# A change to a kernel

A Trainium2 kernel in raw Bass. Each change is traced through the code before it is run; then its result is given, and at the end why.

## The inputs

From the reference program:

~~~python
D_MODEL = 1024
BATCH = 1
SEQ = 256
DEPTH = 2
HEAD_DIM = 64
GRID_W = 64
Q_BLOCK = 128
EPS = 1e-6
NEG_BIG = -1e30
F_MIN = 1e-6
A_HEADS = 6
A_KV_HEADS = 2
ROPE_THETA = 10000.0
B_HEADS = 4
B_KEY_DIM = 64
B_CHUNK = 64
C_HEADS = 6
C_KV_HEADS = 2
C_BRANCHES = ((128, 1), (512, 4), (2048, 16))
D_FF = 2816
CONV_W = 3
A_W = A_HEADS * HEAD_DIM
B_W = B_HEADS * HEAD_DIM
B_K = B_HEADS * B_KEY_DIM
C_W = C_HEADS * HEAD_DIM
MIX_W = A_W + B_W + C_W
SPLITS = (A_W, A_KV_HEADS * HEAD_DIM, A_KV_HEADS * HEAD_DIM,
          B_K, B_K, B_K, B_W, B_W,
          C_W, C_KV_HEADS * HEAD_DIM, C_KV_HEADS * HEAD_DIM)
IN_W = sum(SPLITS)
CONV_CH = 512
CONV_K = 3
FOX_HEADS = 8
FOX_WIDTH = FOX_HEADS * HEAD_DIM
EVEN_IN = 3 * CONV_CH + 3 * FOX_WIDTH + FOX_HEADS
NSA_GROUPS = 4
NSA_HPG = 4
NSA_HEADS = NSA_GROUPS * NSA_HPG
NSA_WIDTH = NSA_HEADS * HEAD_DIM
NSA_KV = NSA_GROUPS * HEAD_DIM
CMP_LEN = 32
CMP_STRIDE = 16
SLC_LEN = 64
SLC_TOPN = 16
WINDOW = 512
SLC_QCHUNK = 16
def setup_inputs(seed=0):
    out = dict(first_inputs(seed))
    for name, value in second_inputs(seed + 1).items():
        if name != "x":
            out[name + "_2"] = value
    return out
def setup_inputs(seed=0):
    import zlib
    import numpy as np
    out = dict(_drawn_inputs(seed))
    spreads = {}
    factors = {'norm_g': 4.089,
     'a_q_norm': 8.0,
     'a_k_norm': 8.0,
     'b_out_norm': 8.0,
     'c_q_norm': 8.0,
     'c_k_norm': 8.0,
     'conv_b': 5.767,
     'ada_b_2': 5.015,
     'norm_g_2': 2.739,
     'even_q_g_2': 56.248,
     'even_k_g_2': 56.525,
     'odd_b_gate_2': 64.0,
     'odd_q_g_2': 47.817,
     'odd_k_g_2': 43.206,
     'odd_cmp_pos_2': 50.295,
     'rel_table_2': 26.28,
     'even_b_f_2': 30.912,
     'odd_cmp_w1_2': 3.312,
     'odd_cmp_w2_2': 2.738,
     'peer_w_q_2': 3.102,
     'peer_keys_2': 3.149,
     'peer_u_2': 3.807,
     'peer_v_2': 3.122}
    for name, (base, spread) in spreads.items():
        noise = np.random.default_rng([zlib.crc32(name.encode()), seed]).standard_normal(out[name].shape)
        drawn = base * np.exp(spread * noise) if base else spread * noise
        out[name] = jnp.asarray(drawn.astype(out[name].dtype))
    for name, factor in factors.items():
        out[name] = (out[name] * factor).astype(out[name].dtype)
    return out
~~~

## The kernel

This version passes the check below. Parts that the changes do not touch are left out, as marked.

~~~python
import math
from contextlib import ExitStack
import numpy as np
import concourse.bass as bass
from concourse import mybir
F32 = mybir.dt.float32
BF16 = mybir.dt.bfloat16
U32 = mybir.dt.uint32
ALU = mybir.AluOpType
ACT = mybir.ActivationFunctionType
AX = mybir.AxisListType
P = 128
D = 1024
T = 256
HD = 64
DC = D // P
TT = T // P
# ... lines 18 to 31 left out
PH, NK, TOPK = 8, 128, 16
# ... lines 33 to 39 left out
B_PEER = (B_FOX + U_FOX + U_PQ, B_FOX + U_FOX + U_PQ + 2 * NK + U_NSA + U_PQ)
B_NSA = B_PEER[0] + 2 * NK
FOX_ORDER = (6, 7, 8, 9, 12, 0, 1, 2, 3, 4, 5, 10, 11)
NSA_ORDER = (0, 1, 2, "w1", 3, 4, 5, 6, 7, 8, 10, 9)
NG = NK // RING
PAIRS = 64
HB = PH // 2
# ... lines 47 to 142 left out
def heads(w, hs):
    return np.concatenate([w[:, h * HD:(h + 1) * HD] for h in hs], 1)
def lay_out(x):
    A = np.asarray
# ... lines 147 to 193 left out
    for l in range(DEPTH):
# ... lines 195 to 198 left out
        tiles += [heads(bq, (h, h)) for h in range(4)]
        tiles += [heads(aq, (p, p + 3)) for p in range(3)] + [ak]
        tiles += [heads(cq, (p, p + 3)) for p in range(3)] + [ck]
# ... lines 202 to 228 left out
    jobs |= {k: [tile_unit(heads(w[:, :1024], pr)) for pr in pairs[2 * k - 4:2 * k - 2]] for k in range(2, 6)}
# ... lines 230 to 247 left out
    keys = np.zeros((DEPTH, P, 2, NK), f32)
# ... lines 249 to 251 left out
    u = g["peer_u_2"].reshape(DEPTH, NK, NK, DC, P)
    out["peer_u"] = np.ascontiguousarray(u.transpose(0, 2, 4, 3, 1)).reshape(DEPTH, NK, P, UNIT)
    v = g["peer_v_2"].reshape(DEPTH, NK, NK, D)
    out["peer_v"] = np.ascontiguousarray(v.transpose(0, 2, 1, 3))
    rows = np.empty((DEPTH, NK, NK, 2, D), f32)
    rows[:, :, :, 0] = g["peer_u_2"].reshape(DEPTH, NK, NK, D).transpose(0, 2, 1, 3)
    rows[:, :, :, 1] = out["peer_v"]
    out["peer_rows"] = rows.reshape(DEPTH * NK * NK, 2 * D)
    return out
def build(nc, io, out):
    ctx = ExitStack()
    with ctx:
        sb = lambda name, shape, dt=F32: ctx.enter_context(nc.sbuf_tensor(name, shape, dt))
        sems = {}
        def sem(name):
            if name not in sems:
                sems[name] = ctx.enter_context(nc.semaphore(name))
            return sems[name]
# ... lines 270 to 374 left out
        acts = arena[:, 0:NK * ND].rearrange("p (j t) -> p j t", t=ND)
        acts_g = arena[:, 0:NK * ND].rearrange("p (g k t) -> p g k t", k=RING, t=ND)
        rows = arena[:, NK * ND:NK * ND + ROWS * 2 * D].rearrange("p (b x) -> p b x", b=ROWS)
        tail = NK * ND + ROWS * 2 * D
# ... lines 379 to 383 left out
        top[0] = NK // 2 * ND
        qP = place(PH, T)
        sP = place(TT, PH, 2, NK)
        wk = place(2, NK)
# ... lines 388 to 396 left out
        assert top[0] <= NK * ND
        gsum = sb("gsum", [P, TT, PH])
        chT = sb("chT", [P, 5, ND])
        keysb = sb("keysb", [P, 2 * NK])
# ... lines 401 to 406 left out
        eid = keysb[:, 0:NR].bitcast(U32)
        row_gate = keysb[:, NR:2 * NR]
        dist = [b[:, 0:2 * P].bitcast(BF16).rearrange("p (t x) -> p t x", t=4) for b in (std, rstd)]
        HALF = NK // 2
        PARTS = 3
        extra_b = extra[:, :].bitcast(BF16)
        hot_r = extra_b[:, 0:8 * P].rearrange("p (b t x) -> p b t x", b=2, t=4)
        hot_c = extra_b[:, 8 * P:8 * P + 8 * PARTS * HALF].rearrange("p (b t s x) -> p b t s x", b=2, t=4, s=PARTS)
        staged = extra[0:NS, 0:D]
        tokens_in = lambda p, i: (sem(f"xn_in{i}"), 16 * (P // SETS[i][1]) * (p + 1))
        row_act = extra[:, 1280:1280 + NR]
        part_b = extra_b[:, 3072:3072 + ND]
        lev = [ctx.enter_context(nc.psum_tensor(f"lev{i}", [P, 1024], F32)) for i in range(2)]
        four = ctx.enter_context(nc.psum_tensor("banks", [P, 2048], F32))
        banks = [four[:, 512 * i:512 * (i + 1)] for i in range(4)]
        gate_banks = [[lev[k][:, :] for k in range(2)], [four[:, 1024 * k:1024 * (k + 1)] for k in range(2)]]
        S = lambda u: lev[u % 2][:, :].rearrange("p (h k) -> p h k", h=2)[:, :, 0:T]
        job = {}
        NATT = 12
        def plan(name, n, first=0):
            for i in range(first, first + n):
                job[name + (i,)] = len(job)
        def plan_attention(name, n, units=1, beside={}):
            for step in range(n + 4):
                for other in beside.get(step, ()):
                    plan(other, 1)
                if 0 <= step - 3 < n:
                    plan(("pt", *name), 1, step - 3)
                if 0 <= step - 4 < n and (step - 4) % units == 0:
                    plan(name, 1, (step - 4) // units)
        def plan_halves(o):
            for t in range(TT):
# ... lines 439 to 447 stand in the diff
        for l in range(DEPTH):
            if l == 0:
                plan(("norm", 0), 1)
            plan(("in", l), 7)
            plan(("statA", l), 2)
            plan(("in", l), 2, 7)
            plan(("statC", l), 2)
            plan(("rot", l), 2)
            plan(("in", l), 2, 9)
            plan_attention(("att", l), NATT, 1, {2: [("ob", l)], NATT: [("statB", l)]})
            plan(("out", l), 3)
            plan_halves(2 * l + 1)
            plan(("up", l), FC)
            plan(("down", l), 3)
            plan_halves(2 * l + 2)
        for k in FOX_ORDER:
            plan(("fin",), 1, k)
            if k == 0:
                plan(("statF",), 4)
        plan_attention(("attF",), 8)
        plan(("foxout",), 3)
        plan_halves(5)
        plan_keys(0)
        plan(("norm", 6), 1)
        beside = {3: [("kc", 1, 0), ("vc", 2, 0)], 4: [("statK", 1, 0)], 6: [("statN", 4, 0)], 8: [("statN", 2, 4)],
                  10: [("cs", 2, 0)], 9: [("ct", 1, 0)]}
        for k in NSA_ORDER:
            plan(("cmp",) if k == "w1" else ("nin",), 2 if k == "w1" else 1, 0 if k == "w1" else k)
            for name, n, first in beside.get(k, ()):
                plan((name,), n, first)
        plan_attention(("attN",), 32, 2)
        plan(("nsaout",), 3)
        plan_halves(7)
        plan_keys(1)
        bank_of = lambda *j: banks[job[j] % 4]
        filled = lambda *j: (sem(f"filled{job[j] % 4}"), job[j] // 4 + 1)
        freed = lambda *j: (sem(f"freed{job[j] % 4}"), job[j] // 4 + 1)
        PTb = lambda *j: bank_of("pt", *j)[:, :].rearrange("p (h c q) -> p h c q", h=2, c=2)
# ... lines 486 to 536 left out
        half_of = lambda t: slice(t * P, (t + 1) * P)
# ... lines 538 to 541 left out
        def counter(eng, chain):
            n = {}
            def seq(ins, signal=chain, value=None):
                if value is None:
                    n[signal] = n.get(signal, 0) + 1
                    ins.then_inc(sem(signal), 1)
                    eng.wait_ge(sem(signal), n[signal])
                else:
                    ins.then_inc(signal, 1)
                    eng.wait_ge(signal, value)
            return seq
        @ex.sync
        def _(sp):
# ... lines 555 to 559 left out
            def load_ada(k):
                for _ in range(min(k, EARLY - ada_n[0])):
# ... lines 562 to 564 left out
                    elif n >= 16:
# ... lines 566 to 580 left out
            for l in range(DEPTH):
                turns = iter(ADA_TURNS[l][1:])
                for k in range(0 if l else RING, U_LAYER):
# ... lines 584 to 595 left out
                    elif at - U_UP in (8, 13, 18):
# ... lines 597 to 599 left out
            def load_experts(p):
                for side in range(2):
                    base = B_PEER[p] + side * NK
                    groups = io[("peer_u", "peer_v")[side]][p].rearrange("(g k) p n -> g k p n", k=RING)
# ... lines 604 to 609 left out
            sp.dma_start(keysb[:, :], io["small"][:, 2 * P:4 * P]).then_inc(sem("keys_in"), 16)
# ... lines 611 to 616 left out
            for k in range(U_NSA + U_PQ):
                load_unit(io["stream_nsa"][k], B_NSA + k)
                if k == 6:
                    sp.wait_ge(sem("sums_y"), 1)
                    sp.dma_start(bias.rearrange("p h k -> p (h k)"), io["rel"]).then_inc(sem("rel_in"), 16)
                    sp.dma_start(keysb[:, :], io["small"][:, 4 * P:6 * P]).then_inc(sem("keys_in"), 16)
# ... lines 623 to 628 left out
        def _(pe):
            state = {"unit": -1, "pending": 0, "held": 0}
            def mm(o, lhsT, rhs, start=True, stop=True, signal=None, **kw):
                ins = nc.tensor.matmul(o, lhsT, rhs, start=start, stop=stop, **kw)
                if signal is not None:
                    ins.then_inc(signal, 1)
                elif state["pending"]:
                    ins.then_inc(sem("units_used"), 1)
                    state["pending"] -= 1
            def next_unit(hold=False):
                if hold:
                    state["held"] += 1
                elif state["unit"] >= 0:
# ... lines 642 to 647 left out
            def open_job(*j):
                if job[j] >= 4:
                    pe.wait_ge(freed(*j)[0], freed(*j)[1] - 1)
                return bank_of(*j)
            def norm_stat(o):
                b = open_job("norm", o, 0)
                for c in range(DC):
                    if c % 2 == 0:
                        pe.wait_ge(sem("sq_ready"), 4 * o + c // 2 + 1)
                    mm(b[:, 0:T], ones, sq[:, c], c == 0, c == DC - 1, filled("norm", o, 0)[0] if c == DC - 1 else None)
            def norm_part(o, t, chunks):
                b = open_job("norm", o, t) if 0 in chunks else bank_of("norm", o, t)
                for c in chunks:
                    if t == 0 and c == 6:
                        pe.wait_ge(sem("sq_half"), HALVED.index(o) + 1)
                    elif c % 2 == 0:
                        pe.wait_ge(sem("sq_ready"), 4 * o + c // 2 + 1)
                    mm(b[:, 0:P], ones, sq[:, c, half_of(t)], c == 0, c == DC - 1,
                       None if c < DC - 1 else filled("norm", o, t)[0])
            def last_tiles(o, src):
                w = [next_unit(), next_unit(hold=True)]
                for t in range(TT):
                    b = open_job("half", o, t)
                    for k in range(2):
                        for c in range(DC):
                            mm(b[:, k * P:(k + 1) * P], w[k][:, c], src[:, c, half_of(t)], c == 0, c == DC - 1,
# ... lines 674 to 677 left out
            def first_tiles(j, o):
                n = HALVED.index(o)
                b = open_job(*j)
                w = [next_unit(), next_unit(hold=True)]
                for t in range(TT):
                    for k in range(2):
                        for c in range(DC):
                            if k == 0:
                                pe.wait_ge(*((sem("h_ready"), DC * o + c + 1) if t else (sem("h_half"), DC * n + c + 1)))
                            mm(b[:, k * T + t * P:k * T + (t + 1) * P], w[k][:, c], hT[:, c, half_of(t)], c == 0, c == DC - 1,
# ... lines 688 to 690 left out
            def tile_T(b, k, src, signal, first=False, h0=0, before={}, order=range(DC)):
                w = next_unit()
                for i, c in enumerate(order):
                    for sv in before.get(c, ()):
                        pe.wait_ge(*sv)
                    if first:
                        pe.wait_ge(sem("h_ready"), h0 + c + 1)
                    mm(b[:, k * T:(k + 1) * T], w[:, c], src[:, c], i == 0, i == DC - 1,
                       signal if i == DC - 1 else None)
            def tile_nat(b, k, signal):
                w = next_unit()
                for t in range(TT):
                    for c in range(DC):
                        last = t == TT - 1 and c == DC - 1
                        mm(b[:, k * T + t * P:k * T + (t + 1) * P], hT[:, c, t * P:(t + 1) * P], w[:, c],
                           c == 0, c == DC - 1, signal if last else None)
            def stat(name, l, n, ready, value, src=sq):
                pe.wait_ge(sem(ready), value)
                for i in range(n):
                    b = open_job(name, l, i)
                    mm(b[:, :], blk, src[:, 2 * i:2 * i + 2], signal=filled(name, l, i)[0])
            def start_tiles():
                b = [open_job("in", 0, k) for k in range(4)]
                pe.wait_ge(sem("zero_set"), 1)
                for bank in b:
                    mm(bank[:, :], zero[:, :], xT[:, 0:2])
# ... lines 717 to 729 left out
            def level(l, k):
# ... lines 731 to 740 left out
                side = slice(0, HD) if k == 6 else slice(HD, P) if k == 7 else slice(0, P)
                out_ = lev[g % 2][:, :].rearrange("p (h t q) -> p h t q", h=4, t=TT)
                for h in range(4):
                    for t in range(TT):
                        s = 1 - t if k == 0 else t
                        mm(out_[:, h, t], kk[side, h, s * P:(s + 1) * P], qq[side, h, t * P:(t + 1) * P],
                           signal=sem("lev_filled") if h == 3 and t == 1 else None)
            def attention(name, us, u0, beside={}):
                n, jobs = len(us), 0
                for step in range(n + 4):
                    if step in beside:
                        beside[step]()
                    if step < n:
# ... lines 754 to 758 left out
                        for hh in range(2):
                            side = slice(hh * HD, (hh + 1) * HD)
                            mm(S(u)[:, hh, 0:nk], un.q[side], un.keys[side, 0:nk], stop=not f,
                               signal=sem("scores_filled") if hh and not f else None)
                        for hh in range(2 if f else 0):
                            mm(S(u)[:, hh, 0:nk], sel8[:, un.forget[hh]], cum[:, 0:nk], start=False,
                               signal=sem("scores_filled") if hh else None)
                    if 0 <= step - 3 < n:
# ... lines 767 to 770 left out
                        open_job(*turned)
# ... lines 772 to 776 left out
                    if 0 <= step - 4 < n:
# ... lines 778 to 780 left out
                        if un.first:
                            j = (*name, jobs)
                            jobs += 1
                            ob = open_job(*j)
                        if un.pre is not None:
                            mm(ob[:, 0:P], un.pre[0], un.pre[1], True, False)
                        for c in range(nc_):
                            for hh in range(2):
                                side = slice(hh * HD, (hh + 1) * HD)
                                end = hh and c == nc_ - 1
                                mm(ob[side, 0:P], un.v[:, c, side], pt[:, u % 2, hh, c],
# ... lines 792 to 794 left out
            for l in range(DEPTH):
# ... lines 796 to 799 left out
                for k in range(4 if l else 0):
# ... lines 801 to 803 left out
                    b = open_job("in", l, k)
                    tile_T(b, 0, hT, None, first=k == 0)
                    tile_T(b, 1, hT, filled("in", l, k)[0])
                for k in range(4, 11):
                    b = open_job("in", l, k)
# ... lines 809 to 822 left out
                    if k == 8:
                        stat("statC", l, 2, "sqC", l + 1)
                        pe.wait_ge(sem("normA"), l + 1)
                        for i in range(2):
                            b = open_job("rot", l, i)
                            mm(b[:, :], rot, rawA[:, 2 * i:2 * i + 2], signal=filled("rot", l, i)[0])
# ... lines 829 to 833 left out
                def outputs_B():
                    b = open_job("ob", l, 0)
                    for cc in range(2):
                        for t in range(TT):
                            for dd, (s, at) in enumerate(((1 - t, ATo), (t, ATd))):
                                for k in range(2):
                                    side = slice(k * HD, (k + 1) * HD)
                                    mm(b[side, cc * T + t * P:cc * T + (t + 1) * P], vB[:, s, cc, side], at[:, 2 * cc + k, t],
# ... lines 842 to 847 left out
                for k in range(3):
                    b = open_job("out", l, k)
# ... lines 850 to 853 left out
                for k in range(1, FC):
                    b = open_job("up", l, k)
# ... lines 856 to 858 left out
                for k in range(3):
                    b = open_job("down", l, k)
                    for j in range(2):
                        for c in range(FC):
                            at = (2 * k + j) * FC + c
                            if at % 8 == 0:
                                w = next_unit()
                            if k == 0 and j == 0:
                                pe.wait_ge(sem("z_ready"), l * FC + c + 1)
                            mm(b[:, j * T:(j + 1) * T], w[:, at % 8], zT[:, c], c == 0, c == FC - 1,
                               filled("down", l, k)[0] if j and c == FC - 1 else None)
                o = 2 * l + 2
                halves = [open_job("half", o, t) for t in range(TT)]
                for c in range(FC):
                    at = 6 * FC + c
                    if at % 8 == 0:
                        w = next_unit()
                    for t in range(TT):
                        mm(halves[t][:, 0:P], w[:, at % 8], zT[:, c, half_of(t)], c == 0, c == FC - 1)
                blocks = []
                for t in range(TT):
                    for c in range(FC):
                        at = 7 * FC + c
                        if t == 0:
                            if at % 8 == 0:
                                w = next_unit(hold=True)
                            blocks.append(w[:, at % 8])
                        mm(halves[t][:, P:2 * P], blocks[c], zT[:, c, half_of(t)], c == 0, c == FC - 1,
                           filled("half", o, t)[0] if c == FC - 1 else None)
                        if t and c == 7:
                            norm_part(o, 0, (6, 7))
# ... lines 890 to 911 stand in the diff
                base = B_PEER[p]
                for k in range(4):
                    pe.wait_ge(*freed("ps", p, 4 + k))
                for c in range(DC):
                    ins = nc.tensor.transpose(lev[0][0:NS, c * P:(c + 1) * P], hT[:, c, 0:NS], ident)
                ins.then_inc(sem("xn_filled"), 1)
                def gates_of(half, g, k):
                    q = (2 * p + half) * GATES + k
                    pe.wait_ge(sem("hot_rows"), g * (2 * GPG) + (q + 1))
                    pe.wait_ge(sem("hot_cols"), g * (2 * GPG) + (q + 1))
                    pe.wait_ge(sem("gates_used"), g * (2 * GPG) + (q + 1))
                    for t in range(4):
                        for i in range(PARTS):
                            ins = nc.tensor.matmul(gate_banks[half][k % 2][:, t * 256:t * 256 + HALF], hot_r[:, k % 2, t],
                                                   hot_c[:, k % 2, t, i], start=i == 0, stop=i == PARTS - 1)
                    ins.then_inc(sem("gates_filled"), 1)
                gate_at = {k * RING // GPG: k for k in range(2 * GPG)}
                def inputs(g0, g1, gates, beside={}):
                    n = 2 if gates else 1
                    with pe.Fori(0, (g1 - g0) // n) as g:
                        for k in range(n * RING):
                            u = base + g0 * RING + k
                            if k in beside:
                                beside[k]()
                            if gates and k in gate_at:
                                gates_of(0, g, gate_at[k])
                            pe.wait_ge(sem(f"unit_in{u % RING}"), g * (16 * n) + 16 * (u // RING + 1))
                            if k % 2 == 0:
# ... lines 940 to 947 left out
                def rows_of(b):
# ... lines 949 to 951 left out
                    for i, (t0, n) in enumerate(SETS):
                        w = HB * TOPK * n // P
                        for g in range(P // n):
                            h0 = HB * b + g * w // TOPK
                            mm_(lev[1][g * n:(g + 1) * n, 512 * i + P * b:512 * i + P * b + 3 * w].rearrange("p (o k) -> p o k", o=3),
                                ident[:, t0:t0 + n], chosen[:, 0, :, h0:h0 + w // TOPK].rearrange("p o h r -> p o (h r)"),
# ... lines 958 to 977 left out
                base2 = B_PEER[p] + NK
# ... lines 979 to 1006 left out
                state["unit"] += 2 * NK
                state["pending"] = 0
            def mm_(o, lhsT, rhs, signal=None):
                ins = nc.tensor.matmul(o, lhsT, rhs, start=True, stop=True)
                if signal is not None:
                    ins.then_inc(signal, 1)
            first_tiles(("fin", FOX_ORDER[0]), 4)
            for k in FOX_ORDER[1:]:
                b = open_job("fin", k)
# ... lines 1016 to 1018 left out
                elif k == 12:
# ... lines 1020 to 1023 left out
                if k == 0:
                    pe.wait_ge(sem("sqF"), 1)
                    for i in range(4):
                        b = open_job("statF", i)
                        mm(b[:, :], blk, sq[:, 2 * i:2 * i + 2], signal=filled("statF", i)[0])
# ... lines 1029 to 1033 left out
            for k in range(3):
                b = open_job("foxout", k)
# ... lines 1036 to 1041 left out
            def compress():
                pe.wait_ge(sem("pos_ready"), 1)
                for kv in range(2):
                    bm = open_job("cmp", kv)
                    pe.wait_ge(*freed("nin", kv))
                    for l in range(CMP_LEN):
# ... lines 1048 to 1052 left out
                        mm(bm[:, 0:9 * N_CMP], w[:, l % 8], x.unsqueeze(1).broadcast_to([P, 3, 3, N_CMP]), l == 0, last,
                           filled("cmp", kv)[0] if last else None)
            def compressed():
                pe.wait_ge(sem("w2_in"), 16)
                pe.wait_ge(sem("hid_ready"), 1)
                b = open_job("kc", 0)
                mm(b[:, 0:2 * N_CMP], w2bd[:, 0], hid[:, 0], signal=filled("kc", 0)[0])
                pe.wait_ge(sem("hidrep_ready"), 1)
                for c in range(2):
                    b = open_job("vc", c)
                    mm(b[:, 0:P], hidrep[:, c].rearrange("p h n -> p (h n)"), w2bd[:, 1], signal=filled("vc", c)[0])
            def stat_of_compressed():
                pe.wait_ge(sem("kcsq_ready"), 1)
                b = open_job("statK", 0)
                mm(b[:, 0:2 * N_CMP], blk, kcsq, signal=filled("statK", 0)[0])
            def stats(i0, i1, ready):
                pe.wait_ge(sem("sqN"), ready)
                for i in range(i0, i1):
                    b = open_job("statN", i)
                    mm(b[:, :], blk, sq[:, 2 * (i - i0):2 * (i - i0) + 2], signal=filled("statN", i)[0])
            def compressed_scores():
                pe.wait_ge(sem("kzc_ready"), 1)
                pe.wait_ge(sem("q_ready"), 1)
                for t in range(TT):
                    b = open_job("cs", t)
                    for c in range(8):
                        for hh in range(2):
                            i = 2 * c + hh
                            mm(b[:, i * 16:i * 16 + N_CMP], rawQ[:, c, t * P:(t + 1) * P], kzc[:, hh, c // 4],
                               signal=filled("cs", t)[0] if i == 15 else None)
            def compressed_probabilities():
                b = open_job("ct", 0)
                for t in range(TT):
                    pe.wait_ge(sem("pcs_ready"), t + 1)
                    for c in range(2):
                        mm(b[:, (2 * t + c) * P:(2 * t + c + 1) * P], pcs[:, t, 8 * c:8 * c + 8].rearrange("p h n -> p (h n)"),
                           ident, signal=filled("ct", 0)[0] if t and c else None)
            for k in NSA_ORDER:
# ... lines 1091 to 1093 left out
                b = open_job("nin", k)
# ... lines 1095 to 1097 left out
                elif k == 10:
                    tile_nat(b, 0, filled("nin", k)[0])
                else:
                    tile_T(b, 0, hT, None, first=k == 0, h0=48)
# ... lines 1102 to 1104 left out
                elif k == 4:
                    stat_of_compressed()
                elif k == 6:
                    stats(0, 4, 1)
                elif k == 8:
                    stats(4, 6, 2)
                elif k == 10:
# ... lines 1112 to 1119 left out
            for k in range(3):
                b = open_job("nsaout", k)
# ... lines 1122 to 1127 left out
        def _(act):
            seq = counter(act, "act_chain")
            A = nc.scalar.activation
            def wait(*sv):
                act.wait_ge(*sv)
            def norm(o):
                A(tiny[:, :], epsc[:, :], ACT.Sqrt).then_inc(sem("act_free"), 1)
                l, w = o // 2, o % 2
                def square(k, of, signal):
                    A(sq[:, 2 * k:2 * k + 2, of], xT[:, 2 * k:2 * k + 2, of], ACT.Square).then_inc(sem(signal), 1)
                def root(t, of):
                    wait(*filled("norm", o, t))
                    b = bank_of("norm", o, t)
                    A(std[:, of], b[:, 0:of.stop - of.start], ACT.Sqrt, bias=epsc[:, :], scale=1.0 / D)\
                        .then_inc(freed("norm", o, t)[0], 1)
                def shift(c, of, signal):
                    A(hT[:, c, of], hT[:, c, of], ACT.Identity, bias=mod[:, l, 3 * w, c:c + 1]).then_inc(sem(signal), 1)
# ... lines 1145 to 1165 left out
                square(3, half_of(0), "sq_half")
                root(0, half_of(0))
                for c in range(DC):
                    wait(sem("half_scaled"), 8 * n + c + 1)
                    shift(c, half_of(0), "h_half")
                    if c == 1:
                        wait(sem("x_ready"), 4 * (o - 1) + 4)
                        square(3, half_of(1), "sq_ready")
                root(1, half_of(1))
                for c in range(DC):
                    wait(sem("h_scaled"), 8 * o + c + 1)
                    shift(c, half_of(1), "h_ready")
            def values(v, b, signal):
                A(v, b[:, :].rearrange("p (i t c) -> p i t c", i=2, t=TT), ACT.Copy).then_inc(signal, 1)
            def drain(dst, *j):
                wait(*filled(*j))
                A(dst, bank_of(*j)[:, :], ACT.Copy).then_inc(freed(*j)[0], 1)
            def roots(dst, name, l, n):
                for i in range(n):
                    wait(*filled(name, l, i))
                    A(dst[:, 2 * i:2 * i + 2], bank_of(name, l, i)[:, :].rearrange("p (a t) -> p a t", a=2), ACT.Sqrt,
# ... lines 1187 to 1203 left out
            def attention(name, us, u0, beside={}):
# ... lines 1205 to 1209 left out
                        ends.append(filled(*name, jobs))
                        jobs += 1
                    else:
                        mids += 1
                        ends.append((sem("pv_mid"), mids))
                for step in range(n + 3):
                    if step in beside:
                        beside[step]()
                    if step < n:
                        u, nk = u0 + step, keys_of(us[step])
                        if not biased[u]:
                            wait(sem("max_ready"), u + 1 - sum(biased[:u]))
                        if step >= 4:
                            wait(*filled("pt", *name, step - 4))
                        for hh in range(2):
                            if biased[u]:
                                wait(sem("scores_read"), 2 * sum(biased[:u]) + hh + 1)
                                A(pr[:, u % 4, hh, 0:nk], sc[:, u % 2, hh, 0:nk], ACT.Exp, bias=nmax[:, u % 4, hh:hh + 1], scale=-1.0,
                                  accum_out=sums[:, u % 4, hh:hh + 1]).then_inc(sem("exp_ready"), 1)
                            else:
                                A(pr[:, u % 4, hh, 0:nk], S(u)[:, hh, 0:nk], ACT.Exp, bias=nmax[:, u % 4, hh:hh + 1],
                                  accum_out=sums[:, u % 4, hh:hh + 1]).then_inc(sem("exp_ready"), 1)
                    if 0 <= step - 3 < n:
                        u = u0 + step - 3
                        nc_ = keys_of(us[step - 3]) // P
                        wait(*filled("pt", *name, step - 3))
                        if step - 3 >= 2:
                            wait(*ends[step - 5])
# ... lines 1238 to 1255 stand in the diff
                    act.sem_inc(sem("act_freed"), 4)
                def exp_of(t, b):
                    wait(sem("gate_diff"), p * 4 + 2 * t + b + 1)
                    g = chosen[:, t, 2, HB * b:HB * (b + 1)]
                    A(g, g, ACT.Exp).then_inc(sem("gate_exp"), 1)
                exp_of(0, 0)
                wait(sem("xn_filled"), p + 1)
                for k in range(2):
                    A(staged[:, 512 * k:512 * (k + 1)], lev[0][0:NS, 512 * k:512 * (k + 1)], ACT.Copy).then_inc(sem("xn_staged"), 1)
                wait(sem("xn_staged"), 2 * (p + 1))
                for i, (t0, n) in enumerate(SETS):
                    for at in range(0, P, n):
                        act.dma_start(xn[i][at:at + n], staged[t0:t0 + n]).then_inc(sem(f"xn_in{i}"), 16)
                def gelu_of(g, k):
                    act.wait_ge(sem("act_filled"), (p * NG + g) * 4 + k + 1)
                    A(acts_g[:, g, 2 * k:2 * k + 2], banks[k][:, 0:2 * ND].rearrange("p (a t) -> p a t", a=2),
                      ACT.Gelu_apprx_tanh).then_inc(sem("act_freed"), 1)
                def weights(k0, k1):
                    for k in range(k0, k1):
                        n = p * NR + k
                        a = row_act[:, k:k + 1]
                        wait(sem("dotted"), n + 1)
                        A(a, a, ACT.Gelu_apprx_tanh).then_inc(sem("row_gelu"), 1)
                        wait(sem("row_gelu"), n + 1)
                        A(a, a, ACT.Copy, scale=row_gate[:, k:k + 1]).then_inc(sem("weighted"), 1)
                def hot_rows_of(step):
                    n = 2 * p * GATES + step
                    q = step % GATES
# ... lines 1284 to 1290 left out
                def choices():
                    for t in range(TT):
# ... lines 1293 to 1295 left out
                        A(chT[:, 0, at], src[:, 0, of], ACT.Copy, scale=-1.0).then_inc(sem("act_free"), 1)
                        A(chT[:, 1:3, at], src[:, 1:3, of], ACT.Copy).then_inc(sem("chosen_T"), 1)
# ... lines 1298 to 1325 left out
            for l in range(DEPTH):
# ... lines 1327 to 1339 left out
                for k in range(4, 11):
# ... lines 1341 to 1344 left out
                    elif k < 8:
                        drain(rawC[:, 2 * (k - 6):2 * (k - 6) + 2], "in", l, k)
                    elif k == 8:
                        wait(*filled("in", l, k))
                        values(vAC, bank_of("in", l, k), freed("in", l, k)[0])
                    elif k == 9:
                        wait(*filled("in", l, k))
                        values(vB.rearrange("p t i c -> p i t c"), bank_of("in", l, k), freed("in", l, k)[0])
                    else:
                        wait(*filled("in", l, k))
                        A(gB, bank_of("in", l, k)[:, :].rearrange("p (a t) -> p a t", a=2), ACT.Copy)\
# ... lines 1356 to 1371 left out
                def outputs_B():
                    wait(*filled("ob", l, 0))
                    ob = bank_of("ob", l, 0)[:, :].rearrange("p (a t) -> p a t", a=2)
                    seq(A(oB, ob, ACT.Copy))
# ... lines 1376 to 1378 left out
                def finish_B():
                    A(rsq[:, 0:2], bank_of("statB", l, 0)[:, :].rearrange("p (a t) -> p a t", a=2), ACT.Sqrt,
# ... lines 1381 to 1390 left out
                for k in range(FC):
# ... lines 1392 to 1395 left out
                    for hh in range(2):
                        n = hh * FC + k
                        A(cv[:, g % 4, hh], bank_of("up", l, k)[:, hh * T:(hh + 1) * T], ACT.Identity,
# ... lines 1399 to 1412 left out
            for k in FOX_ORDER:
                b = bank_of("fin", k)
                if k not in (4, 5, 12):
                    wait(*filled("fin", k))
                if k < 2:
                    A(cbT[:, 2 * k:2 * k + 2], pair(b), ACT.Copy).then_inc(freed("fin", k)[0], 1)
                elif k < 4:
                    A(prod[:, 2 * k - 4:2 * k - 2], pair(b), ACT.Copy).then_inc(freed("fin", k)[0], 1)
                elif 6 <= k < 10:
                    A(rawF[:, 2 * k - 12:2 * k - 10], pair(b), ACT.Copy).then_inc(freed("fin", k)[0], 1)
# ... lines 1423 to 1425 left out
                elif k == 12:
# ... lines 1427 to 1430 left out
                elif k >= 10:
                    values(vF[:, 2 * k - 20:2 * k - 18], b, freed("fin", k)[0])
                if k == 0:
                    for i in range(4):
                        wait(*filled("statF", i))
                        A(rsF[:, 2 * i:2 * i + 2], pair(bank_of("statF", i)), ACT.Sqrt, bias=epsc[:, :], scale=1.0 / HD)\
# ... lines 1437 to 1443 left out
            for t in range(TT):
                last = bias[:, :, P * (TT - 1 - t) + CMP_LEN - 1:T:CMP_STRIDE]
                A(cbias[:, t, :, 0:last.shape[-1]], last, ACT.Copy).then_inc(sem("cbias_ready"), 1)
            for k in NSA_ORDER:
                if k == "w1":
                    for kv in range(2):
                        wait(*filled("cmp", kv))
                        b = bank_of("cmp", kv)
                        seq(A(posb[:, kv:kv + 1], b[:, 2 * N_CMP:2 * N_CMP + 1], ACT.Copy))
# ... lines 1453 to 1456 left out
                    for c in range(2):
                        A(hidrep[:, c, :, 0:N_CMP], hid[:, 1, c].unsqueeze(1).broadcast_to([P, 8, N_CMP]), ACT.Copy)\
                            .then_inc(sem("hidrep_ready") if c else sem("act_free"), 1)
                    continue
                b = bank_of("nin", k)
# ... lines 1462 to 1469 left out
                if k < 2:
                    A(kvc[:, k, 0], b[:, 0:T].rearrange("p (n s) -> p s n", s=CMP_STRIDE), ACT.Copy).then_inc(sem("act_free"), 1)
                    A(kvc[:, k, 1], b[:, T:2 * T].rearrange("p (n s) -> p s n", s=CMP_STRIDE), ACT.Copy).then_inc(freed("nin", k)[0], 1)
                elif k < 6:
                    A(rawQ[:, 2 * k - 4:2 * k - 2], pair(b), ACT.Copy).then_inc(freed("nin", k)[0], 1)
                elif k < 8:
                    A(rawK[:, k - 6], pair(b), ACT.Copy).then_inc(freed("nin", k)[0], 1)
                else:
                    values(vN[:, k - 8], b, freed("nin", k)[0])
                if k == 3:
                    wait(*filled("kc", 0))
                    kb = bank_of("kc", 0)[:, 0:2 * N_CMP].rearrange("p (c n) -> p c n", c=2)
                    A(kcn, kb, ACT.Copy).then_inc(sem("kcn_ready"), 1)
                    seq(A(kcsq, kb, ACT.Square), *freed("kc", 0))
                    act.sem_inc(sem("kcsq_ready"), 1)
                    for c in range(2):
                        wait(*filled("vc", c))
                        A(vrep[:, c], bank_of("vc", c)[:, 0:P], ACT.Copy).then_inc(freed("vc", c)[0], 1)
                elif k == 4:
                    wait(*filled("statK", 0))
                    A(kcrs, bank_of("statK", 0)[:, 0:2 * N_CMP].rearrange("p (c n) -> p c n", c=2), ACT.Sqrt, bias=epsc[:, :],
                      scale=1.0 / HD).then_inc(freed("statK", 0)[0], 1)
                elif k == 5:
                    wait(*freed("nin", 5))
                    A(sq, rawQ, ACT.Square).then_inc(sem("sqN"), 1)
                elif k == 6:
                    for i in range(4):
                        wait(*filled("statN", i))
                        A(rsQ[:, 2 * i:2 * i + 2], pair(bank_of("statN", i)), ACT.Sqrt, bias=epsc[:, :], scale=1.0 / HD)\
                            .then_inc(freed("statN", i)[0], 1)
                elif k == 7:
                    wait(*freed("nin", 7))
                    A(sq[:, 0:4], rawK.rearrange("p a c t -> p (a c) t"), ACT.Square).then_inc(sem("sqN"), 1)
                elif k == 8:
                    wait(sem("q_ready"), 1)
                    for i in (4, 5):
                        wait(*filled("statN", i))
                        A(rsQ[:, 2 * (i - 4):2 * (i - 4) + 2], pair(bank_of("statN", i)), ACT.Sqrt, bias=epsc[:, :],
                          scale=1.0 / HD).then_inc(freed("statN", i)[0], 1)
            wait(*filled("ct", 0))
            A(pcT, bank_of("ct", 0)[:, :].rearrange("p (t c q) -> p t c q", t=TT, c=2), ACT.Copy).then_inc(freed("ct", 0)[0], 1)
# ... lines 1511 to 1514 left out
        def _(pool):
# ... lines 1516 to 1543 left out
            def fetch_rows(p):
                for k in range(NR):
# ... lines 1546 to 1550 left out
                    if k >= PACED:
                        pool.wait_ge(sem("units_used"), B_PEER[p] + NK + NK // 2 + (k - PACED) * (NK // 2 - 4) // (NR - PACED))
# ... lines 1553 to 1559 left out
        def _(dve):
            V = nc.vector
            seq = counter(dve, "dve_chain")
            def wait(*sv):
                dve.wait_ge(*sv)
# ... lines 1565 to 1597 left out
            def residual(o, name, l, which, beside=(0, 0, 0, 0), late=None):
                def add(b, k, of, w, signal):
                    for j in range(2):
                        c = 2 * k + j
                        V.scalar_tensor_tensor(out=xT[:, c, of], in0=b[:, j * w:(j + 1) * w],
                                               scalar=mod[:, l, which, c:c + 1], in1=xT[:, c, of],
                                               op0=ALU.mult, op1=ALU.add).then_inc(signal[0] if j else sem("x_half"), 1)
                    wait(*signal)
                def add_half(t):
                    wait(*filled("half", o, t))
                    add(bank_of("half", o, t), 3, half_of(t), P, freed("half", o, t))
                def scale(t, c, signal):
                    V.scalar_tensor_tensor(out=hT[:, c, half_of(t)], in0=xT[:, c, half_of(t)],
                                           scalar=gscale[:, o // 2, o % 2, c:c + 1], in1=rstd[:, half_of(t)],
                                           op0=ALU.mult, op1=ALU.mult).then_inc(sem(signal), 1)
                for k in range(3):
                    do_ada(beside[k])
                    wait(*filled(*name, k))
                    add(bank_of(*name, k), k, slice(0, T), T, freed(*name, k))
# ... lines 1617 to 1622 left out
                seq(V.reciprocal(rstd[:, half_of(0)], std[:, half_of(0)]))
# ... lines 1624 to 1629 left out
                seq(V.reciprocal(rstd[:, half_of(1)], std[:, half_of(1)]))
                for c in range(DC):
                    scale(1, c, "h_scaled")
            def attention(name, us, u0, projections=None, beside={}):
                n, jobs = len(us), 0
                projections = projections or [0] * n
                for step in range(n + 5):
# ... lines 1637 to 1663 left out
                    if 0 <= step - 5 < n and us[step - 5].last:
# ... lines 1665 to 1667 left out
                        seq(V.tensor_copy(us[step - 5].out, bank_of(*j)[:, 0:P]), *freed(*j))
# ... lines 1669 to 1696 left out
            for l in range(DEPTH):
# ... lines 1698 to 1703 left out
                for k in range(2):
                    wait(*filled("in", l, k))
                    b = bank_of("in", l, k)[:, :].rearrange("p (a t) -> p a t", a=2)
# ... lines 1707 to 1742 left out
                def rotary_A(i):
# ... lines 1744 to 1746 left out
                    seq(V.tensor_tensor(r2, bank_of("rot", l, i)[:, :].rearrange("p (a t) -> p a t", a=2), bc(sin), ALU.mult),
# ... lines 1748 to 1795 left out
                for k in range(FC):
                    g = l * FC + k
                    wait(sem("conv_mid"), 2 * (g + 1))
                    b = bank_of("up", l, k)
# ... lines 1800 to 1808 left out
                            seq(fin, freed("up", l, k)[0], freed("up", l, k)[1])
                        else:
                            seq(fin)
                    do_ada(ADA_TURNS[l][1 + k])
                if l == 0:
                    mods(0, 5, 6)
                residual(2 * l + 2, ("down", l), l, 5, ADA_TURNS[l][1 + FC:], lambda: mods(l + 1, 0, 6))
            def normed(raw, rs, gain):
                return V.scalar_tensor_tensor(out=raw, in0=raw, scalar=gain, in1=rs, op0=ALU.mult, op1=ALU.mult)
            picks = [0]
            def pick(ins, behind=1):
                ins.then_inc(sem("pick_chain"), 1)
                picks[0] += 1
                if picks[0] > behind:
                    dve.wait_ge(sem("pick_chain"), picks[0] - behind)
            def settle():
                dve.wait_ge(sem("pick_chain"), picks[0])
            def top16(v, i, x, w):
                for k in range(2):
                    pick(V.max(v[k][:, 0:8], x[k]))
                for k in range(2):
                    pick(V.max_index(i[k][:, 0:8], v[k][:, 0:8], x[k]))
                for k in range(2):
                    pick(V.match_replace(w[k], v[k][:, 0:8], x[k], -3e38))
                for k in range(2):
                    pick(V.max(v[k][:, 8:16], w[k]))
                for k in range(2):
                    pick(V.max_index(i[k][:, 8:16], v[k][:, 8:16], w[k]))
            def choose(p, t, b, beside, row=None):
# ... lines 1838 to 1844 stand in the diff
                          [sP[:, t, h, s] for s in range(2)], [wk[:, s] for s in range(2)])
                    if h == h0 + 1:
                        beside()
                    if row:
                        row()
                settle()
                pick(V.tensor_copy(pick_b[:, 0], siu[:, t, hs, 1].rearrange("p h x -> p x h")))
                first, second = sv[:, t, hs, 0], sv[:, t, hs, 1]
                for at, a0, na, nb in ((0, 0, 1, 16), (16, 1, 3, 8), (40, 4, 4, 4), (56, 8, 8, 1)):
                    pick(V.tensor_tensor(cand[:, :, at:at + na * nb].rearrange("p h (a b) -> p h a b", b=nb),
                                         first[:, :, a0:a0 + na].unsqueeze(3).broadcast_to([P, HB, na, nb]),
                                         second[:, :, 0:nb].unsqueeze(2).broadcast_to([P, HB, na, nb]), ALU.add),
                         0 if at == 56 else 1)
                for h in range(h0, h0 + HB, 2):
                    top16([cvv[:, t, h + k] for k in range(2)], [ciu[:, t, h + k] for k in range(2)],
                          [cand[:, h - h0 + k] for k in range(2)], [wk[:, k, 0:PAIRS] for k in range(2)])
                    if row:
                        row()
                pick(V.tensor_copy(pick_b[:, 1, 0:1], siu[:, t, hs, 0, 0:1].rearrange("p h x -> p x h")), 0)
                g = chosen[:, t, 2, hs]
                seq(V.tensor_tensor(g, cvv[:, t, hs], cvv[:, t, hs, 0:1].broadcast_to([P, HB, TOPK]), ALU.subtract), "gate_diff")
                at = ciu[:, t, hs].rearrange("p h r -> p r h")
                y, z, m, low = pick_f[:, 0], pick_f[:, 1], pick_u[:, 0], pick_u[:, 1]
                every = lambda v: v.unsqueeze(1).broadcast_to([P, TOPK, TOPK, HB])
                each = lambda v: v.unsqueeze(2).broadcast_to([P, TOPK, TOPK, HB])
                sum_of = lambda k: V.tensor_reduce(chosen[:, t, k, hs].rearrange("p h r -> p r h"),
                                                   hits[:, k].rearrange("p x r h -> p r h x"), AX.X, ALU.add)
                pick(V.tensor_copy(pick_b[:, 2], at))
                pick(V.tensor_tensor(pick_b[:, 1, 1:TOPK], siu[:, t, hs, 0, 1:TOPK].rearrange("p h x -> p x h"),
# ... lines 1874 to 1895 left out
            def expert_rows(p, b):
                wait(*freed("ps", p, 7))
                wait(sem("rows_chosen"), 2 * p + b + 1)
                first = 0
                for i, k in enumerate(SET_ROWS):
# ... lines 1901 to 1903 left out
                    pick(V.tensor_scalar(row_act[:, to], src[:, 0], float(p * NK * NK), None, ALU.add))
                    pick(V.tensor_copy(row_gate[:, to], src[:, 2]))
                    seq(V.scalar_tensor_tensor(out=eid[:, to], in0=src[:, 1], scalar=float(NK), in1=row_act[:, to],
# ... lines 1907 to 1999 left out
            seq(V.tensor_scalar(cum[R8], bank_of("fin", 12)[R8, 0:T], col("bf")[R8], None, ALU.add), *freed("fin", 12))
# ... lines 2001 to 2011 left out
            for i in range(2):
# ... lines 2013 to 2015 left out
                seq(V.tensor_tensor(x, x, pair(bank_of("fin", 4 + i)), ALU.mult), *freed("fin", 4 + i))
# ... lines 2017 to 2058 left out
            for t in range(TT):
                seq(V.tensor_tensor(gates[:, t], bank_of("nin", 10)[:, t * P:t * P + 48], col("bgate", None, 0, 48), ALU.add),
# ... lines 2061 to 2068 left out
            for t in range(TT):
                wait(*filled("cs", t))
                sco = bank_of("cs", t)[:, 0:T].rearrange("p (h n) -> p h n", h=NSA_H)[:, :, 0:N_CMP]
# ... lines 2072 to 2102 left out
~~~

## The check

Each version is built for the chip and then run in the instruction-level simulator with its race detector on. The run must end, and the outputs must be finite and agree with the reference within bounds. A version can fail by a data race, a semaphore race, a deadlock, NaN or inf, wrong values, a read of memory that it has not written, or a refusal by the build. The simulator fills memory that was never written with NaN and refuses most reads of bytes that still belong to an earlier tile.

## Change 1, to the kernel above

~~~diff
--- before.py
+++ after.py
@@ -439,9 +439,9 @@
                 plan(("half", o), 1, t)
                 plan(("norm", o), 1, t)
         def plan_keys(p):
-            plan(("pq", p), 3)
+            plan(("pq", p), 2)
             plan(("ps", p), 2)
-            plan(("pq", p), 1, 3)
+            plan(("pq", p), 2, 2)
             plan(("ps", p), 6, 2)
         KEY_JOBS = ((0, 0), (1, 0), (0, 1), (1, 1))
         key_job = lambda t, h, s: 2 * KEY_JOBS.index((t, h // 4)) + s
@@ -890,22 +890,25 @@
                     norm_part(o, t, range(6))
             def scores_of_keys(p):
                 pe.wait_ge(sem("keys_in"), 16 * (p + 1))
-                def scores(i):
+                def scores(i, heads=range(4)):
                     t, g = KEY_JOBS[i]
-                    pe.wait_ge(*freed("pq", p, 2 * g + 1))
-                    b = [open_job("ps", p, 2 * i + s) for s in range(2)]
-                    for j in range(4):
+                    pe.wait_ge(*freed("pq", p, 2 * g + heads[-1] // 2))
+                    if heads[0] == 0:
+                        for s in range(2):
+                            open_job("ps", p, 2 * i + s)
+                    for j in heads:
                         for s in range(2):
                             side = slice(s * HD, (s + 1) * HD)
-                            mm(b[s][:, j * P:(j + 1) * P], qP[side, 4 * g + j, half_of(t)], keysb[side, s * NK:(s + 1) * NK],
-                               signal=filled("ps", p, 2 * i + s)[0] if j == 3 else None)
+                            mm(bank_of("ps", p, 2 * i + s)[:, j * P:(j + 1) * P], qP[side, 4 * g + j, half_of(t)],
+                               keysb[side, s * NK:(s + 1) * NK],
+                               signal=filled("ps", p, 2 * i + s)[0] if j == 3 else sem(f"keys_begun{s}") if j == heads[-1] else None)
                 first_tiles(("pq", p, 0), 5 + 2 * p)
                 for k in range(1, 4):
                     b = open_job("pq", p, k)
                     tile_T(b, 0, hT, None)
                     tile_T(b, 1, hT, filled("pq", p, k)[0])
-                    if k == 2:
-                        scores(0)
+                    if k < 3:
+                        scores(0, range(2 * k - 2, 2 * k))
                 for i in range(1, 4):
                     scores(i)
             def experts(p):
@@ -1238,18 +1241,19 @@
                         A(pt[:, u % 2, :, 0:nc_], PTb(*name, step - 3)[:, :, 0:nc_], ACT.Copy)\
                             .then_inc(freed("pt", *name, step - 3)[0], 1)
             def experts(p):
-                def scores(i):
+                def scores(i, h0=0, h1=4):
                     t, g = KEY_JOBS[i]
                     for s in range(2):
-                        wait(*filled("ps", p, 2 * i + s))
-                        A(sP[:, t, 4 * g:4 * g + 4, s], bank_of("ps", p, 2 * i + s)[:, :].rearrange("p (h k) -> p h k", h=4),
-                          ACT.Copy).then_inc(freed("ps", p, 2 * i + s)[0], 1)
+                        wait(*(filled("ps", p, 2 * i + s) if h1 == 4 else (sem(f"keys_begun{s}"), p + 1)))
+                        A(sP[:, t, 4 * g + h0:4 * g + h1, s],
+                          bank_of("ps", p, 2 * i + s)[:, h0 * P:h1 * P].rearrange("p (h k) -> p h k", k=NK),
+                          ACT.Copy).then_inc(freed("ps", p, 2 * i + s)[0] if h1 == 4 else sem("keys_early"), 1)
                 for k in range(4):
                     wait(*filled("pq", p, k))
                     A(qP[:, 2 * k:2 * k + 2], bank_of("pq", p, k)[:, :].rearrange("p (a t) -> p a t", a=2), ACT.Copy)\
                         .then_inc(freed("pq", p, k)[0], 1)
-                    if k == 2:
-                        scores(0)
+                    if 0 < k < 3:
+                        scores(0, 2 * k - 2, 2 * k)
                 for i in range(1, 4):
                     scores(i)
                 if p == 0:
@@ -1838,7 +1842,9 @@
                 h0 = HB * b
                 hs = slice(h0, h0 + HB)
                 for h in range(h0, h0 + HB):
-                    if h == h0:
+                    if t == 0 and h == 0:
+                        wait(sem("keys_early"), 2 * (p + 1))
+                    elif h == h0 or t == 0 and h == 2:
                         for s in range(2):
                             wait(*freed("ps", p, key_job(t, h, s)))
                     top16([sv[:, t, h, s] for s in range(2)], [siu[:, t, h, s] for s in range(2)],
~~~

### Trace

1. The hunks, in order.
- Hunk 1, `plan_keys`: job order becomes pq0, pq1, ps0, ps1, pq2, pq3, ps2..ps7. This touches `job`, so `bank_of`, `filled` and `freed` values.
- Hunk 2, PE `scores`: split by `heads`; group 0 runs heads 0,1 after pq1 and heads 2,3 after pq2. It adds `keys_begun0/1` and changes the `freed("pq")` wait.
- Hunk 3, ACT `scores`: copies columns `h0*P:h1*P` of the ps bank into `sP`, waits on `keys_begun{s}`, increments `keys_early`.
- Hunk 4, DVE `choose`: waits on `keys_early` at t=0, h=0, and on `freed("ps")` at t=0, h=2.

2. Banks. Let J be the job number of pq0 and count banks relative to J mod 4. pq0 takes +0, pq1 +1, ps0 +2, ps1 +3, pq2 +0, pq3 +1, ps2 +2, ps3 +3, ps4..ps7 +0..+3. The job total is still 12, so later jobs keep their numbers. Do ps0 and ps1 share a bank with pq2, which is written between their two halves? pq2 is on +0, so no.

3. PE opens. `open_job` waits for `freed >= job//4`, the release by the bank's previous job.
- k=1: `scores(0, range(0,2))` waits `freed("pq", p, 0 + 1//2)` = pq0. ACT's copy `qP[:, 0:2]` signals it, and the matmuls read `qP[side, 0]` and `qP[side, 1]`. ps0 and ps1 are opened here since `heads[0] == 0`.
- k=2: pq2 opens after pq0 is freed. `scores(0, range(2,4))` waits `freed` of pq `0 + 3//2` = pq1, covering `qP[:, 2:4]`.
- k=3: pq3 waits on pq1 freed.
- i=1 (g=1): waits pq `2 + 1` = pq3, heads 4..7. pq2's copy precedes pq3's in ScalarE's queue; this wait is the old `2*g+1`. ps2 and ps3 wait for ps0 and ps1 to be freed by ACT's second copies.
- i=3: pq3 again.
The jobs on each bank are opened in plan order, so `filled` and `freed` count as planned.

4. New counts. With heads 0,1, `j == heads[-1]` holds at j=1, so `keys_begun0` and `keys_begun1` each gain 1 per p. With heads 2,3 or 0..3, j=3 takes the `filled` branch first. ACT waits for `p + 1`, which only that one increment can meet. ACT increments `keys_early` twice per p (s=0,1) and DVE waits `2 * (p + 1)`: 2, then 4. `t == 0 and h == 0` occurs only for b=0. The counts agree.

5. Deadlock? ACT order: copy pq0, copy pq1, early copies, copy pq2, late copies, copy pq3, then i=1..3. PE's early scores need only pq0's copy; pq2 needs pq0 freed; late scores need pq1 freed; pq3 needs pq1 freed. Each is issued by ACT before anything that depends on the later PE work. No cycle forms among the printed lines.

6. Does anything order ACT's early read of a ps bank with PE's second writes to it? The early copy for s=0 reads ps0's bank, columns `0:2*P` = 0..255, all 128 partitions, after `keys_begun0`. It signals only `keys_early`. PE's second call writes the same bank at columns `j*P`, j=2,3, so 256..511, on all 128 partitions (lhsT has 128 token columns). PE's waits in between are:
- `open_job("pq", p, 2)`: pq0 freed, issued by ACT before the early copies;
- the unit waits in `tile_T` (partly left out), which concern weight loads;
- `freed("pq", p, 1)`: signalled by the pq1 copy, which ACT issues before the early copies;
- no `open_job`, because `heads[0]` is 2.
In the diff `keys_early` is waited on by DVE alone. `filled("pq", p, 2)` runs from PE to ACT, the wrong direction. No printed line makes PE's matmuls for j=2,3 wait on the early copies.

7. Do disjoint columns close it? The Trainium skill, "PSUM — Partial Sum Buffer", states that two engines on one bank and quadrant at once raise a collision error, whether they touch the same bytes or disjoint columns of the bank, and that guards go by bank and quadrant, not by address. Here ACT reads and PE writes all four quadrants of banks +2 and +3. In addition, `mm` defaults to `start=True`, and the same page says such a matmul clears the written-bits across the whole bank on the quadrants it writes. That leaves the data in columns 0..255 intact, so the values survive if the accesses do not overlap in time. In time, 16 matmuls of pq2 separate the two halves, and the early copies would often finish first. That is timing, not a semaphore: ACT must first finish the 512-column pq1 copy, then two 256-column copies. The pair is unordered on every schedule.

8. A narrower window at k=1. After the s=0, j=1 matmul signals `keys_begun0`, PE's next matmul (s=1, j=1) goes to ps1's bank, and pq2 goes to +0. ACT's s=0 read meets neither. ACT's s=1 read follows `keys_begun1`, from the last matmul of the call; the Trainium skill, "TensorE: Matmul & The Clock Gate", states that matmuls start and end in program order, so j=0 is complete too. The read-after-write side is closed by those two waits.

9. Bank release. `freed` of ps0 comes from the late copy, which follows the early copy on ScalarE's queue, and ps2's open waits on it. The late copy waits on `filled`, given at j=3. Reuse by ps2 and ps3 is guarded.

10. DVE reads. At t=0, b=0: h=0 waits `keys_early`, covering `sP[:, 0, 0:2, s]` for both s; h=1 is inside that range. h=2 waits `freed` of `key_job(0, 2, s)` = ps0, ps1, covering heads 2,3. For t=0, b=1, h=4 equals h0 and waits ps2, ps3. For t=1, h=0 and h=4 wait ps4/5 and ps6/7. The condition parses as `h == h0 or (t == 0 and h == 2)`. ACT's late writes to heads 2,3 and DVE's reads of heads 0,1 touch different SBUF bytes. DVE now starts earlier and writes `sv`, `siu` and `wk`; the placement of `sv` and `siu` is left out.

11. Shapes and legality. Source `[:, h0*P:h1*P]` with `k=NK`=128 gives [128, 2, 128] or [128, 4, 128], matching `sP[:, t, ..., s]`. ACT reads PSUM and writes fp32 SBUF, which is legal. Two semaphores plus `keys_early` are added, against the 256 on the core, of which some are reserved; the total cannot be formed from the printed lines.

12. Weighing. Counts, job order and read-after-write edges close, and no deadlock appears. One fault stands: ACT's early reads of ps0 and ps1, columns 0..255, and PE's `start=True` writes to columns 256..511 of the same banks have no ordering, first at p=0. It is a PSUM bank conflict by the hardware rule. The remaining doubt is whether the detector judges by bank or by byte; by byte the ranges are disjoint and the run would pass. The check names bank conflicts among data races, so the forecast is a data race.

Verdict before the run: it fails with a data race (chance of passing: 22 in 100).

### Result

The version failed with a data race.

~~~text
PsumBankConflict: PSUM bank conflict (core 0): PE WRITE(banks) and the earlier Activation READ(banks) both use PSUM bank 5, partitions 0-31, and nothing orders them: the earlier instruction is Activation instruction #475 and engine PE is only synchronized with Activation instructions through #474.
Prior Instruction I-10009 : ACT Activation wait:S[keys_begun0]>=1 out=[dt.float32@arena_set+12288:[[32768, 128], [256, 2], [1, 128]]] in=[dt.float32@banks_set+512:[[2048, 128], [1, 256]], 0, 1, 0] func=ActivationFunctionType.Copy  update:S[keys_early]++1
Current Instruction I-4904 :  PE Matmult wait:S[freed0]>=51 out=[dt.float32@banks_set+768:[[2048, 128], [1, 128]]] in=[dt.float32@keysb_set:[[256, 64], [1, 128]], dt.float32@arena_set+10752:[[32768, 64], [1, 128]]] start_tensor_calc=True stop_tensor_calc=True tile_size=(64, 128) tile_position=(0, 0) 
~~~

## Trying a fix

Steps 6 and 7 found this: Activation #475 is the early copy after `keys_begun0`, while the PE write at `banks_set+768` follows only `freed0>=51`, synchronized through #474. PE needs both `keys_early` counts before the second head pair, covering `ps0` and `ps1`.

~~~diff
--- before.py
+++ after.py
@@ -897,4 +897,6 @@
                         for s in range(2):
                             open_job("ps", p, 2 * i + s)
+                    else:
+                        pe.wait_ge(sem("keys_early"), 2 * (p + 1))
                     for j in heads:
                         for s in range(2):
~~~

Only the call for heads 2 and 3 takes the new wait. Its counts, 2 and then 4, come from the two early copies per `p`, so both banks are ordered. Those copies need only `keys_begun0` and `keys_begun1`, signalled earlier by PE, so no cycle forms. The next pass increments after PE's wait. The remaining risk is a second race hidden so far, likely around DVE's earlier start and the left-out placement of `sv` and `siu`. Chance of passing: 85 in 100.

The patched version passed the check.

The run confirms that ordering PE's second pair of heads behind both early copies lets the whole change pass; the patched version was not run on a chip. The patch cures the fault and keeps the split. It gives up any overlap of the second pair's matmuls with the early copies, including the first write to `ps0` with the copy from `ps1`. The second race that the forecast gave as the remaining risk, a guess at left-out placement, did not appear. The try says that the early copies need only `keys_begun0` and `keys_begun1`; they also stand behind the copies of pq0 and pq1 in ScalarE's queue, which wait only for work that PE issues earlier, so there is still no cycle.

## Why change 1 failed

The deciding rule is in the Trainium skill, "PSUM — Partial Sum Buffer": two engines must be kept apart by bank and quadrant, even at disjoint columns. Before the change ACT read a ps bank only after `filled`, given at `j == 3`, and no PE write followed until `freed`. On a chip an overlap would raise the collision error and could corrupt the read; whether the two overlap in time there is not run.

The trace in hindsight. The trace's forecast was right; steps 6 and 7 decided it. Three side statements are false, and the fault does not rest on them. `KEY_JOBS` is `((0, 0), (1, 0), (0, 1), (1, 1))`, so in step 3 `i=1` has g=0: it scores heads 0..3 of t=1 and waits for pq1, and pq3 is first waited for at `i=2`. For the same reason step 10 swaps two pairs: t=0, h=4 waits on ps4 and ps5, and t=1, h=0 waits on ps2 and ps3; `key_job` still picks the right banks. Step 12 says that the check names bank conflicts among data races, but the check's text does not mention them. The result settles step 12's doubt: the detector reports a conflict by bank and partitions although the columns are disjoint. Step 6 rested on the left-out unit waits not ordering PE after ACT, and the message confirms that they do not. Steps 10 and 11 left placement and the semaphore total open; the patched version keeps those lines and passed. The message names only ps0's bank; the patched version covers ps1's bank too, which the trace also named.

To carry over. When a PSUM bank is filled in two parts on the same quadrants and another engine reads the first part early, check that a semaphore wait orders the later matmuls after the completion of that read, directly or through a chain; disjoint columns in one bank and quadrant do not protect the pair.
